# A change to a kernel

A Trainium2 kernel in raw Bass. Each change is traced through the code before it is run; then its result is given, and at the end why.

## The inputs

From the reference program:

~~~python
D_MODEL = 1024
BATCH = 1
SEQ = 512
DEPTH = 1
GRID_W = 64
CTX_LEN = 256
N_MIXERS = 4
EPS = 1e-6
N_MOD = 6
FNET_GROUPS = 4
FNET_GROUP_DIM = D_MODEL // FNET_GROUPS
NA_HEADS = 16
NA_HEAD_DIM = D_MODEL // NA_HEADS
NA_WIN_ROWS = 8
NA_WIN_COLS = 16
SG_CHUNK = 128
SG_GROUPS = 4
SG_DIM = D_MODEL
SG_GROUP_DIM = SG_DIM // SG_GROUPS
ATT_HEADS = 16
ATT_KV_HEADS = 4
ATT_GROUP = ATT_HEADS // ATT_KV_HEADS
ATT_HEAD_DIM = D_MODEL // ATT_HEADS
ATT_Q_BLOCK = 128
ROPE_THETA = 10000.0
FFN_DIM = 2816
FFN_CONV = 3
MIX_WIDTH = D_MODEL
RWKV_WIDTH = MIX_WIDTH // 2
POOL_WIDTH = MIX_WIDTH - RWKV_WIDTH
HEAD_SIZE = 64
N_HEADS = RWKV_WIDTH // HEAD_SIZE
D_DECAY_LORA = max(32, int(round(1.8 * RWKV_WIDTH ** 0.5 / 32)) * 32)
D_AAA_LORA = max(32, int(round(1.8 * RWKV_WIDTH ** 0.5 / 32)) * 32)
D_GATE_LORA = max(32, int(round(0.6 * RWKV_WIDTH ** 0.8 / 32)) * 32)
POOL_WINDOWS = (2, 4, 8, 16)
N_POOL_GROUPS = len(POOL_WINDOWS)
RWKV_COLS = sum(SPLIT_SIZES[:6])
def setup_inputs(seed=0):
    out = dict(first_inputs(seed))
    for name, value in second_inputs(seed + 1).items():
        if name != "x":
            out[name + "_2"] = value
    return out
def setup_inputs(seed=0):
    import zlib
    import numpy as np
    out = dict(_drawn_inputs(seed))
    spreads = {}
    factors = {'b_mod': 4.217,
     'g_norm_mix': 8.0,
     'g_norm_ffn': 7.515,
     'b_ffn_conv': 38.191,
     'w_lora_up_2': 7.835,
     'a0_2': 4.908,
     'ln_b_2': 8.0,
     'k_k_2': 3.08}
    for name, (base, spread) in spreads.items():
        noise = np.random.default_rng([zlib.crc32(name.encode()), seed]).standard_normal(out[name].shape)
        drawn = base * np.exp(spread * noise) if base else spread * noise
        out[name] = jnp.asarray(drawn.astype(out[name].dtype))
    for name, factor in factors.items():
        out[name] = (out[name] * factor).astype(out[name].dtype)
    return out
~~~

## The kernel

This version passes the check below. Parts that the changes do not touch are left out, as marked.

~~~python
from contextlib import ExitStack
import numpy as np
import concourse.bass as bass
from concourse import mybir
P = 128
T = 512
D = 1024
KT = D // P
F = 2816
FT = F // P
TT_ = T // P
FG = 256
# ... lines 13 to 15 left out
RW = 512
HS = 64
PAIRS = RW // P
CH = 64
NCH = T // CH
NCP = NCH // 2
EPS = 1e-6
GN_EPS = 64e-5
L2_EPS = 1e-12
KAPPA = float(np.exp(-0.5))
WINDOWS = (2, 4, 8, 16)
PADW = 16
# ... lines 28 to 35 stand in the diff
NRW = len(IN_SHIFTED)
IN_STARTS_RW = [IN_FIRST[name] + P * p for name, p in IN_SHIFTED]
U_DFT = 0
U_FNET = 1
U_UP0 = U_FNET + KT
# ... lines 41 to 43 left out
U_IN = U_DN1 + FT
U_OUT = U_IN + len(IN_STARTS)
U_UP2 = U_OUT + KT
# ... lines 47 to 49 left out
AHEAD = 3
LOW_PARTS = 4
HALF = T // 2
# ... lines 53 to 57 left out
for _name, _n in (("c", KT), ("b_mod", 6 * KT), ("g_mix", KT), ("g_ffn", KT), ("conv", 3 * FT), ("b_conv", FT),
                  ("g_ffn1", KT), ("g_in", KT), ("mu", len(IN_STARTS_RW)), ("w0", PAIRS), ("a0", PAIRS),
                  ("k_k", PAIRS), ("k_a", PAIRS), ("r_k", PAIRS), ("ln_w", PAIRS), ("ln_b", PAIRS),
# ... lines 61 to 72 left out
    last, turns, res = {}, {}, []
# ... lines 74 to 83 left out
        res.append((n, flag, turns[flag], last.get(n)))
        last[n] = i
    return res
class Buffers:
    def __init__(self, bank, AA, MBR, MK, BT, KT, VT, GH, MT, TT, X, S, RP, OV):
# ... lines 89 to 99 stand in the diff
    return CLEARS.index(name) + 1
def at(steps, pair, name):
# ... lines 102 to 108 stand in the diff
    even, odd, after_even = lane(0), lane(1), closing()
# ... lines 110 to 117 stand in the diff
        next(odd)
    for _ in odd:
        next(after_even, None)
    for _ in after_even:
        pass
def build(nc, a_vec, a_const, a_mask, a_x, a_xt, a_cs, a_wmod, a_w, a_lora, a_pool, out):
# ... lines 124 to 127 left out
    with ExitStack() as ctx:
# ... lines 129 to 200 left out
        rV, rBonus, rG = tiles("rV", 16, 4), tiles("rBonus", 20, 4), tiles("rG", 24, 4)
        pooled = tiles("pooled", 28, 4)
        pk = [tiles(f"pk{p}", n)[:, 0, :] for p, n in enumerate((32, 33, 30, 31))]
        sq = [t[:, 0, :] for t in (tiles("sq0", 34), tiles("sq1", 35), tiles("sq2", 18), tiles("sq3", 19))]
        rt, rkt = tiles("rt", 36, 2), tiles("rkt", 38, 2)
        wa, gx, scan_mask = tiles("wa", 39), tiles("gx", 40), tiles("scan_mask", 41)
# ... lines 207 to 225 left out
        def half_set(n, **places):
            def w(name, shape):
                return view(f"{name}{n}", shape, places[name])
            return Buffers(
# ... lines 230 to 232 left out
                RP=view(f"RP{n}", [P, T], places["MK"] + 8 * T), OV=view(f"OV{n}", [P, T], places["MK"] + 12 * T))
# ... lines 234 to 239 left out
        ps = ctx.enter_context(nc.psum_tensor("ps", [P, 8, T], f32))
# ... lines 241 to 269 left out
        def _(sp):
# ... lines 271 to 335 left out
            for h in range(2):
                for m in range(KT):
                    sp.wait_ge(sem("y_out"), h * KT + m + 1)
                    sp.dma_start(out[m * P:(m + 1) * P, h * HALF:(h + 1) * HALF], act_out[:, m, h * HALF:(h + 1) * HALF]).then_inc(sem("stored"), 16)
            sp.wait_ge(sem("stored"), 16 * 2 * KT)
        @block.gpsimd
        def _(pool):
            def low(u, slot):
                pool.wait_ge(hi_done, u + 1)
                for q in range(LOW_PARTS):
                    c = slice(q * D // LOW_PARTS, (q + 1) * D // LOW_PARTS)
                    ins = nc.gpsimd.tensor_tensor(w_lo[:, slot, c], raw[:, slot, c], w_hi[:, slot, c].bitcast(f32), SUB)
                    ins.then_inc(lo_done if q == LOW_PARTS - 1 else sem("lo_part"), 1)
            def low_through(first, last):
                n = first
                while n % RING and n < last:
                    low(n, n % RING)
                    n += 1
                turns = (last - n) // RING
                if turns > 1:
                    with pool.Fori(0, turns) as i:
                        for j in range(RING):
                            low(i * RING + (n + j), j)
                    n += turns * RING
                while n < last:
                    low(n, n % RING)
                    n += 1
# ... lines 363 to 365 left out
                    pool.wait_ge(s["nx_sq"], m + 1)
                    if m > 1:
                        pool.wait_ge(s["nx_sum"], m - 1)
                    nc.gpsimd.tensor_tensor(sumsq[:, :], sq_buf[:, 0, :] if m == 1 else sumsq[:, :], sq_buf[:, m, :], ADD).then_inc(s["nx_sum"], 1)
            low_through(0, U_UP1 + AHEAD - 1)
# ... lines 371 to 377 stand in the diff
                    n_chain[0] += 1
                    ins.then_inc(sem("pool_chain"), 1)
                    pool.wait_ge(sem("pool_chain"), n_chain[0])
                x = pooled[:, g, :]
                pool.wait_ge(sem("in_read"), IN_ORDER.index(("pool", g)) + 1)
# ... lines 383 to 385 left out
                while k < win:
                    dst = pool_b if src is not pool_b else pool_c
# ... lines 388 to 394 left out
            n_chain = [0]
            def cleared(t):
                nc.gpsimd.memset(t[:, :, :], 0.0).then_inc(sem("cleared"), 1)
            pool.wait_ge(sem("bc_mm"), PAIRS)
            n_chain[0] += 1
# ... lines 400 to 408 stand in the diff
            cleared(sets[0].TT)
            cleared(sets[0].X)
            cleared(sets[0].S)
            cleared(sets[1].X)
            pool.wait_ge(unit_used, U_OUT)
# ... lines 414 to 416 left out
            def pair(p):
                pe_did, ve_did, ac_did, _ = step_waits(pool, p)
                b = sets[p % 2]
                def did(name, ins):
                    n_step[p % 2] += 1
                    assert at(PO_STEPS, p, name) == n_step[p % 2]
                    ins.then_inc(pool_step[p % 2], 1)
# ... lines 424 to 426 left out
                if p >= 2:
                    pool.wait_ge(tensor_step[p % 2], at(PE_STEPS, p - 2, "Wb"))
# ... lines 429 to 436 left out
                for e in (0, 2):
                    r = slice(e * SB, (e + 1) * SB)
                    ins = nc.gpsimd.tensor_copy(b.X[r, :, (e + 1) * SB:(e + 2) * SB], off[r, p * NSYS:(p + 1) * NSYS, :])
# ... lines 440 to 442 left out
                if p == 1:
                    pool.wait_ge(pool_step[1], at(PO_STEPS, 1, "X"))
                    pool.wait_ge(tensor_step[0], at(PE_STEPS, 0, "tV"))
                    pool.wait_ge(tensor_step[1], at(PE_STEPS, 1, "tV"))
                    cleared(sets[1].TT)
                    pool.wait_ge(tensor_step[0], at(PE_STEPS, 0, "K1"))
                    pool.wait_ge(tensor_step[1], at(PE_STEPS, 1, "K1"))
                    cleared(sets[1].S)
                    pool.wait_ge(sem("in_read"), len(IN_ORDER))
# ... lines 452 to 459 left out
            def closing():
                nonlocal u_next
                for name in ("Nb", "Nb", "Nb", f"S{NCH - 2}"):
                    yield
                    pool.wait_ge(tensor_step[1], at(PE_STEPS, PAIRS - 1, name))
# ... lines 465 to 477 left out
        def _(act):
            def after(s, n):
                act.wait_ge(s, n)
            def high(u, slot, turn, first=False):
# ... lines 482 to 484 left out
                nc.scalar.activation(w_hi[:, slot, :], raw[:, slot, :], ACT.Copy).then_inc(hi_done, 1)
# ... lines 486 to 500 left out
            nc.scalar.activation(cs_hi, cs_raw[:, :, :].rearrange("p a b -> p (a b)"), ACT.Copy).then_inc(sem("cs_hi"), 1)
            after(sem("x_rstd"), 1)
            for t in range(TT_):
                nc.scalar.activation(xn_hi[:, t * D:(t + 1) * D], x_tok[:, t, :], ACT.Copy, scale=x_ss[:, t:t + 1]).then_inc(sem("xn_hi"), 1)
            after(sem("cs_lo"), 1)
            for m in range(KT):
                b = 2 * (m % 3)
                after(sem("seq_mm"), m + 1)
                nc.scalar.activation(y_raw[:, m, 0:NCOS], ps[:, b, 0:NCOS], ACT.Copy).then_inc(sem("y_raw"), 1)
                nc.scalar.activation(y_raw[:, m, NCOS:NF], ps[:, b + 1, 0:NSIN], ACT.Copy).then_inc(sem("y_raw"), 1)
            high_n(0)
            after(sem("dc"), 1)
            nc.scalar.activation(y_hi.rearrange("p (m f) -> p m f", f=NF)[:, :, 0], y_dc, ACT.Copy).then_inc(sem("dc_hi"), 1)
            for m in range(KT):
                nc.scalar.activation(y_hi[:, m * NF + 1:(m + 1) * NF], y_raw[:, m, 1:NF], ACT.Copy, scale=gain[:, m:m + 1]).then_inc(sem("y_hi"), 1)
            for t in range(KT):
                after(sem("chan_mm"), t + 1)
                nc.scalar.activation(q_buf[:, t % 2, :], ps[:, 2 * (t % 3) + 1, 0:NSIN], ACT.Copy).then_inc(sem("q_new"), 1)
                after(sem("f_new"), t + 1)
                nc.scalar.activation(act_hi[:, t, :], f_buf[:, t % 2, :], ACT.Copy).then_inc(sem("f_hi"), 1)
# ... lines 521 to 535 left out
            def root(which):
                after(sem("stat"), turn_of(which))
                nc.scalar.activation(rstd[:, :], ps[:, 6, :], ACT.Sqrt, bias=v("eps"), scale=1.0 / D).then_inc(sem("sd"), 1)
            root("x0")
            for m in range(KT):
# ... lines 541 to 545 left out
                nc.scalar.activation(act_hi[:, m, :], a_buf[:, m % 2, :], ACT.Copy).then_inc(sem("a_hi"), 1)
            def ffn(stage, u_up, u_dn):
                s, done = ffn_sems(stage), stage * FT
                def up_pair(i, first):
                    for q in range(2):
# ... lines 551 to 562 left out
                        nc.scalar.activation(hid_hi[:, bass.ds(j * T, T)], g_buf[:, q, :], ACT.Copy).then_inc(s["hid_hi"], 1)
# ... lines 564 to 572 left out
            def next_input(s, m, g):
                after(s["x_new"], m + 1)
                nc.scalar.activation(act_hi[:, m, :], xT[:, m, :], ACT.Copy, scale=v(g, m)).then_inc(s["nx_hi"], 1)
# ... lines 576 to 582 left out
            for m in range(KT):
                after(s0["x_new"], m + 1)
                nc.scalar.activation(act_hi[:, m, :], xT[:, m, :], ACT.Copy, scale=g_both[:, m:m + 1]).then_inc(s0["nx_hi"], 1)
# ... lines 586 to 589 left out
            nc.scalar.activation(sumsq[:, :], ps[:, 6, :], ACT.Sqrt, bias=v("eps"), scale=1.0 / D).then_inc(sem("sd"), 1)
            after(sem("mid_ms"), 1)
            nc.scalar.activation(rstd[:, :], rstd[:, :], ACT.Sqrt).then_inc(sem("sd"), 1)
# ... lines 593 to 597 left out
            def own_share(name, p, dst):
                i = IN_SHIFTED.index((name, p))
                after(sem("in_read"), IN_ORDER.index((name, p)) + 1)
# ... lines 601 to 604 left out
                nc.scalar.activation(dst, pads[:, i % 2, 1:T + 1], ACT.Copy, scale=one_minus_mu[:, i:i + 1]).then_inc(sem("in_part"), 1)
            def in_new(name, p=0):
                after(sem("in_new"), IN_SHIFTED.index((name, p)) + 1)
            def decay_gates(p):
                b = 4 + 2 * (p % 2)
                after(sem("za_mm"), p + 1)
                nc.scalar.activation(rA[:, p, :], ps[:, b, :], ACT.Sigmoid, bias=v("w0", p))
                nc.scalar.activation(rB[:, p, :], ps[:, b + 1, :], ACT.Sigmoid, bias=v("a0", p)).then_inc(sem("za_read"), 1)
            def key_gain(p):
                after(sem("za_read"), p + 1)
                nc.scalar.activation(rBonus[:, p, :], rB[:, p, :], ACT.Identity, bias=one_minus_ka[:, p:p + 1], scale=v("k_a", p)).then_inc(sem("key_gain"), 1)
# ... lines 616 to 621 left out
            def key_square(p):
                in_new("k", p)
                nc.scalar.activation(sq[p], pk[p], ACT.Square, scale=v("k_k", p)).then_inc(sem("sq_ready"), 1)
            def key_norms():
                after(sem("ss_mm"), 1)
                nc.scalar.activation(norms[:, :, :], ps[:, 4, 0:PAIRS * NSYS].rearrange("q (p s) -> q p s", s=NSYS), ACT.Sqrt).then_inc(sem("nr_ready"), 1)
            def widen(p):
                after(sem("nr_inv"), 1)
                nc.scalar.activation(sq[p].rearrange("q (s k) -> q s k", k=HS), norms[:, p, :].unsqueeze(2).to_broadcast([P, NSYS, HS]), ACT.Copy).then_inc(sem("nr_wide"), 1)
            def gate_out(p):
                after(sem("g_mm"), p + 1)
                nc.scalar.activation(rG[:, p, :], ps[:, 6 + p % 2, :], ACT.Copy).then_inc(sem("g_read"), 1)
            def tri_out(p):
                b = 6 - 2 * (p % 2)
                after(sem("tri_mm"), p + 1)
                src = ps[:, b:b + 2, :].rearrange("q b t -> q (b t)").rearrange("q (s t) -> q s t", t=P)
                dst = slice(p * NSYS, (p + 1) * NSYS)
                for e in (0, 2):
                    r = slice(e * SB, (e + 1) * SB)
                    nc.scalar.activation(off[r, dst, :], src[r, :, (e + 1) * SB:(e + 2) * SB], ACT.Copy)
                for e in range(4):
                    r = slice(e * SB, (e + 1) * SB)
                    ins = nc.scalar.activation(tri_g[r, dst, :], src[r, :, e * SB:(e + 1) * SB], ACT.Copy)
                ins.then_inc(sem("tri_read"), 1)
            for i in range(len(IN_STARTS)):
# ... lines 647 to 654 stand in the diff
                    in_new("wa")
                    nc.scalar.activation(wa[0:32, 0, :], wa[0:32, 0, :], ACT.Tanh).then_inc(sem("wa_ready"), 1)
                if i == 1:
                    in_new("gx")
                    nc.scalar.activation(gx[:, 0, :], gx[:, 0, :], ACT.Sigmoid).then_inc(sem("g_in"), 1)
# ... lines 660 to 697 stand in the diff
                b = sets[p % 2]
                def did(name, ins):
                    n_step[p % 2] += 1
                    assert at(AC_STEPS, p, name) == n_step[p % 2], name
                    ins.then_inc(scalar_step[p % 2], 1)
                def copy(name, dst, bank, *pattern, **sizes):
                    pe_did(name)
                    src = ps[:, b.bank + bank, :]
                    did(name, nc.scalar.activation(dst, src.rearrange(*pattern, **sizes) if pattern else src, ACT.Copy))
                copy("tA", b.AA[:, :, :, 0:HS], 0, "q (c h k) -> q c h k", c=NCP, h=2)
                copy("tB", b.BT[:, :], 1)
                copy("tK", b.KT[:, :], 2)
                copy("tV", b.VT[:, :], 3)
# ... lines 711 to 717 stand in the diff
                if p >= 2:
                    act.wait_ge(tensor_step[p % 2], at(PE_STEPS, p - 2, "GHb"))
                for e in range(4):
                    r = slice(e * SB, (e + 1) * SB)
                    ins = nc.scalar.activation(b.TT[r, :, e * SB:(e + 1) * SB], tri_t[r, p * NSYS:(p + 1) * NSYS, :], ACT.Copy)
                did("TT", ins)
                copy("G1a", b.G1[:, 0:2, :, :], 0, "q (c h t) -> q c h t", c=2, h=2)
                yield
                copy("Wa", b.W[:, 0:2, :, :], 2, "q (c h t) -> q c h t", c=2, h=2)
                yield
                copy("GHa", b.GH[:, :, 0:4, :], 0, "q (s g k) -> q g s k", s=4, g=2)
                yield
                copy("OV", b.OV[:, :], 2)
# ... lines 731 to 735 left out
                ve_did("yc")
                did("sq", nc.scalar.activation(rK[:, p, :], rB[:, p, :], ACT.Square))
                yield
                pe_did("var")
                did("sd", nc.scalar.activation(norms[:, p, :], ps[:, b.bank + 1, 0:NSYS], ACT.Sqrt, bias=v("gn_eps"), scale=1.0 / HS))
                yield
                ve_did("inv")
                did("wide", nc.scalar.activation(rK[:, p, :].rearrange("q (s k) -> q s k", k=HS), norms[:, p, :].unsqueeze(2).to_broadcast([P, NSYS, HS]), ACT.Copy))
                yield
                yield
            def mix_hi(p):
                nc.scalar.activation(act_hi[:, p, :], rG[:, p, :], ACT.Copy).then_inc(sem("mix_hi"), 1)
            def pool_hi(g):
                after(sem("pool_mm"), g + 1)
                nc.scalar.activation(act_hi[:, PAIRS + g, :], ps[:, g, :], ACT.Copy, scale=v("pool_scale", g)).then_inc(sem("pool_hi"), 1)
            def closing():
                act.wait_ge(vector_step[0], at(VE_STEPS, PAIRS - 2, "out"))
                mix_hi(0)
                act.wait_ge(vector_step[1], at(VE_STEPS, PAIRS - 3, "out"))
# ... lines 755 to 762 left out
                act.wait_ge(tensor_step[1], at(PE_STEPS, PAIRS - 1, "OV"))
# ... lines 764 to 768 left out
                act.wait_ge(vector_step[1], at(VE_STEPS, PAIRS - 1, "Y"))
                high_n(U_OUT + RING - 1)
            in_turns(pair, closing)
            act.wait_ge(vector_step[1], at(VE_STEPS, PAIRS - 1, "out"))
# ... lines 773 to 775 left out
            def x2_high(m):
                after(sem("act_free"), m + 1)
                after(sem("x2_new"), m + 1)
                nc.scalar.activation(act_hi[:, m, :], xT[:, m, :], ACT.Copy, scale=v("g_ffn2", m)).then_inc(sem("x2_hi"), 1)
# ... lines 780 to 793 left out
            def y_widen(h):
                after(sem("y_inv"), h + 1)
                nc.scalar.activation(y_wide[:, h, :, :], norms[:, h, 0:2].unsqueeze(2).to_broadcast([P, 2, P]), ACT.Copy).then_inc(sem("y_wide"), 1)
# ... lines 797 to 809 left out
        def _(ve):
            after = ve.wait_ge
            count = {}
            def chain(ins, name=None):
                s = v_chain if name is None else sem(name)
# ... lines 815 to 901 left out
            def inverse(which, name=None):
                after(sem("sd"), turn_of(which))
# ... lines 904 to 915 left out
            def ffn(stage, u_up):
# ... lines 917 to 950 left out
                if stage == 1:
                    ve.wait_ge(sem("sd"), turn_of("f0"))
# ... lines 953 to 958 left out
            def next_x(stage, scale, g):
# ... lines 960 to 980 left out
                if stage == 0:
# ... lines 982 to 986 left out
                    after(sem("sd"), turn_of("f0"))
# ... lines 988 to 990 left out
                    after(sem("sd"), turn_of("mid"))
# ... lines 992 to 1005 left out
            def normed(name, p):
                i, u = IN_SHIFTED.index((name, p)), IN_ORDER.index((name, p))
                after(unit_used, U_IN + u + 1)
                tt(pads[:, i % 2, 1:T + 1], ps[:, u % 4, :], rstd[:, :], MUL, "in_read")
            def shifted(name, p, dst):
                i = IN_SHIFTED.index((name, p))
                after(sem("in_part"), i + 1)
                stt(dst, pads[:, i % 2, 0:T], v("mu", i), dst, MUL, ADD, "in_new")
# ... lines 1014 to 1017 left out
            def key(p):
                after(sem("key_gain"), p + 1)
                tt(rBonus[:, p, :], rBonus[:, p, :], pk[p], MUL)
            def key_norms():
                after(sem("nr_ready"), 1)
                tsc(norms[:, :, :], norms[:, :, :], L2_EPS, None, MAX, ALU.bypass)
                chain(nc.vector.reciprocal(norms[:, :, :], norms[:, :, :]), "nr_inv")
            def key_unit(p):
                after(sem("bc_mm"), p + 1)
                stt(pk[p], pk[p], v("k_k", p), ps[:, 4 + p, :], MUL, MUL, "bc_read")
            def removal(p):
                after(sem("exps"), 2 * p + 2)
                stt(rA[:, p, :], pk[p], -1.0, rA[:, p, :], MUL, MUL)
                tt(pk[p], pk[p], rB[:, p, :], MUL)
                tt(rB[:, p, :], pk[p], rK[:, p, :], MUL, "removed")
            def receptance(p):
                if p >= 2:
                    after(sem("bonus_mm"), p - 1)
                stt(rkt[:, p % 2, :], rt[:, p % 2, :], v("r_k", p), rBonus[:, p, :], MUL, MUL, "rk_ready")
                after(sem("exps"), 2 * p + 2)
                tt(rR[:, p, :], rt[:, p % 2, :], rR[:, p, :], MUL, "r_used")
            def bonus(p):
                after(sem("bonus_mm"), p + 1)
                after(sem("key_in"), p + 1)
                tt(rBonus[:, p, :], ps[:, (6, 7, 4, 5)[p], :], rV[:, p, :], MUL, "prep")
            def pool_input(g):
                i = IN_ORDER.index(("pool", g))
                after(unit_used, U_IN + i + 1)
                tt(pooled[:, g, :], ps[:, i % 4, :], rstd[:, :], MUL, "in_read")
            def triangles():
                after(sem("tri_read"), PAIRS)
                chain(nc.vector.transpose(tri_m[:, :, :], tri_g[:, :, :].rearrange("p n t -> p t n")))
                after(sem("tri_unit"), 1)
                after(sem("g_mm"), PAIRS)
                yield
                for u in range(SB - 1):
                    n_t, n_s = SB - 1 - u, u + 1
                    prod = tri_p[:, 0:n_t * n_s].rearrange("p (t s) -> p t s", s=n_s)
                    tt(prod, tri_x[:, u:u + 1, 0:n_s].to_broadcast([P, n_t, n_s]), tri_m[:, u + 1:SB, u:u + 1].to_broadcast([P, n_t, n_s]), MUL)
                    rows = tri_x[:, u + 1:SB, 0:n_s]
                    tt(rows, rows, prod, ADD)
                    yield
                chain(nc.vector.transpose(tri_t[:, :, :].rearrange("p n t -> p t n"), tri_x[:, :, :]), "tri_done")
            solve = triangles()
            def solve_steps(n):
# ... lines 1063 to 1115 stand in the diff
                def did(name, ins):
                    n_step[p % 2] += 1
                    assert at(VE_STEPS, p, name) == n_step[p % 2], name
# ... lines 1119 to 1127 stand in the diff
                for h, name in enumerate(("LRa", "LRb")):
                    pe_did("LR")
                    did(name, nc.vector.tensor_tensor(b.MBR[:, :, h, :], bank(h).rearrange("q (c t) -> q c t", t=P), mask_incl.unsqueeze(1).to_broadcast([P, NCP, P]), MUL))
                def keys(k, banks):
                    for h in range(2):
                        pe_did(f"K{k}")
                        did(f"K{k}{'ab'[h]}", nc.vector.tensor_tensor(
# ... lines 1135 to 1145 stand in the diff
                yield
                pe_did("Wb")
                did("Wb", nc.vector.tensor_copy(b.W[:, 2:4, :, :], bank(3).rearrange("q (c h t) -> q c h t", c=2, h=2)))
                yield
                pe_did("GHb")
                did("GHb", nc.vector.tensor_copy(b.GH[:, :, 4:8, :], bank(1).rearrange("q (s g k) -> q g s k", s=4, g=2)))
                yield
                pe_did("RP")
                did("RP", nc.vector.tensor_tensor(b.RP[:, :], bank(3), rR[:, p, :], ADD))
                yield
                heads = [(slice(h * HS, (h + 1) * HS)) for h in range(2)]
                for half, k, odd in (("a", 0, 0), ("b", 1, 1)):
                    pe_did(f"MT{half}")
                    after(sem("cleared"), cleared_through(f"MT{p % 2}"))
                    for r in heads:
                        ins = nc.vector.tensor_tensor(b.MT[r, odd:NCH:2, r], bank(k)[r, :].rearrange("q (c t) -> q c t", t=P)[:, :, r],
                                                      ident[r, r].unsqueeze(1).to_broadcast([HS, NCP, HS]), ADD)
                        if r is heads[0]:
                            ins.then_inc(sem("n_chain"), 1)
                    did(f"MT{half}", ins)
                for half, k, odd in (("a", 3, 0), ("b", 2, 1)):
                    pe_did(f"N{half}")
                    after(sem("cleared"), cleared_through(f"S{p % 2}"))
                    for r in heads:
                        ins = nc.vector.tensor_tensor(b.S[r, odd:NCH:2, r], bank(k)[r, :].rearrange("q (c t) -> q c t", t=P)[:, :, r],
                                                      pchunk[r, p, odd:NCH:2].unsqueeze(2).to_broadcast([HS, NCP, HS]), MUL)
                        if r is heads[0]:
                            ins.then_inc(sem("n_chain"), 1)
                    did(f"N{half}", ins)
                yield
                for c in range(1, NCH - 1):
                    pe_did(f"S{c}")
# ... lines 1178 to 1184 left out
                did("Y", nc.vector.tensor_tensor(y[:, CH:T], bank(3)[:, CH:T], b.OV[:, CH:T], ADD))
                yield
                pe_did("mean")
                ve_did("Y")
                did("yc", nc.vector.scalar_tensor_tensor(y, bank(0), -1.0 / HS, y, MUL, ADD))
                yield
                ac_did("sd")
                did("inv", nc.vector.reciprocal(norms[:, p, :], norms[:, p, :]))
                yield
                pe_did("bc")
                did("yn", nc.vector.scalar_tensor_tensor(y, y, v("ln_w", p), bank(2), MUL, MUL))
                yield
                ve_did("yn")
                stt(y, y, v("ln_b", p), rBonus[:, p, :], ADD, ADD)
                did("out", nc.vector.tensor_tensor(rG[:, p, :], y, rG[:, p, :], MUL))
# ... lines 1200 to 1203 left out
            def pool_lo(g):
                after(sem("pool_hi"), g + 1)
                stt(act_lo[:, PAIRS + g, :], ps[:, g, :], v("pool_scale", g), act_hi[:, PAIRS + g, :].bitcast(f32), MUL, SUB, "pool_lo")
            def closing():
# ... lines 1208 to 1211 left out
                mix_lo(2)
                pool_lo(0)
                yield
                pool_lo(1)
                pool_lo(2)
# ... lines 1217 to 1223 stand in the diff
                tt(xT[:, m, :], ps[:, m % 4, :], xT[:, m, :], ADD, "x2_new")
            def x2_sum(m):
                after(sem("x2_sq"), m + 1)
                tt(sumsq[:, :], sumsq[:, :], sq_buf[:, m, :], ADD, "x2_sum")
            def x2_low(m):
# ... lines 1229 to 1242 left out
            def x_out(h, m):
                x = slice(h * HALF, (h + 1) * HALF)
# ... lines 1245 to 1249 left out
            def y_tile(h, m):
                x = slice(h * HALF, (h + 1) * HALF)
                after(sem("y_bc"), h + 1)
                after(s2["x_new"], h * KT + m + 1)
                nc.vector.scalar_tensor_tensor(act_out[:, m, x], xT[:, m, x], v("g_last", m), ps[:, 1 + h, 0:HALF], MUL, MUL).then_inc(sem("y_out"), 1)
# ... lines 1255 to 1271 left out
        def _(pe):
# ... lines 1273 to 1437 left out
            def decay_product(p):
# ... lines 1439 to 1445 left out
                nc.tensor.matmul(ps[:, b + 1, :], lora[:, 1, cols], wa[:, 0, :], start=True, stop=True).then_inc(sem("za_mm"), 1)
            def gate_product(p):
                after(sem("g_in"), 1)
                after(sem("za_read"), PAIRS)
                if p > 1:
                    after(sem("g_read"), p - 1)
                nc.tensor.matmul(ps[:, 6 + p % 2, :], g_lora[:, p * P:(p + 1) * P], gx[:, 0, :], start=True, stop=True).then_inc(sem("g_mm"), 1)
            def key_sums():
                after(sem("za_read"), PAIRS - 1)
                for p in range(PAIRS):
                    after(sem("sq_ready"), p + 1)
                    for t in range(TT_):
                        last = nc.tensor.matmul(ps[:, 4, p * NSYS + 2 * t:p * NSYS + 2 * t + 2], sq[p][:, t * P:(t + 1) * P], bones[:, 0:P:HS], start=True, stop=True)
                last.then_inc(sem("ss_mm"), 1)
            def key_scale(p):
                after(sem("nr_wide"), p + 1)
                if p >= 2:
                    after(sem("g_read"), p + 1)
                for t in range(TT_):
                    last = nc.tensor.matmul(ps[:, 4 + p, t * P:(t + 1) * P], sq[p][:, t * P:(t + 1) * P], ident, start=True, stop=True)
                last.then_inc(sem("bc_mm"), 1)
            def triangle_grams(p):
                b = 6 - 2 * (p % 2)
                after(sem("removed"), p + 1)
                after(sem("bc_read"), PAIRS)
                if p >= 2:
                    after(sem("tri_read"), p - 1)
                for c in range(NCP):
                    for h in range(2):
                        r, cols = slice(h * HS, (h + 1) * HS), slice(c * P, (c + 1) * P)
                        last = nc.tensor.matmul(ps[:, b + h, cols], rB[r, p, cols], rA[r, p, cols], start=True, stop=True)
                last.then_inc(sem("tri_mm"), 1)
            def bonus_product(p):
                after(sem("rk_ready"), p + 1)
# ... lines 1480 to 1514 stand in the diff
                if i >= 4:
                    after(sem("in_read"), i - 3)
                unit_by_output(U_IN + i, (U_IN + i) % RING, i % 4, s1["nx_lo"] if i == 0 else None)
                if i == 0:
# ... lines 1519 to 1522 left out
            def pair(p):
                _, ve_did, ac_did, po_did = step_waits(pe, p)
                b = sets[p % 2]
                def did(name, ins):
                    n_step[p % 2] += 1
                    assert at(PE_STEPS, p, name) == n_step[p % 2], name
                    ins.then_inc(tensor_step[p % 2], 1)
                def bank(k):
                    return ps[:, b.bank + k, :]
                for k, (name, src) in enumerate((("tA", rA), ("tB", rB), ("tK", rK), ("tV", rV))):
                    if p >= 2:
                        steps, names, read = ((vector_step, VE_STEPS, "yc"), (scalar_step, AC_STEPS, "sd"), (vector_step, VE_STEPS, "yn"), (vector_step, VE_STEPS, "Y"))[k]
# ... lines 1535 to 1537 left out
                    if name == "tK":
                        after(sem("key_in"), p + 1)
                    for c in range(NCP):
                        cols = slice(c * P, (c + 1) * P)
                        last = nc.tensor.transpose(bank(k)[:, cols], src[:, p, cols], ident)
                    did(name, last)
                yield
                ac_did("tB")
                for c in range(NCP):
                    for h in range(2):
                        r, cols = slice(h * HS, (h + 1) * HS), slice(c * P, (c + 1) * P)
                        last = nc.tensor.matmul(bank(h)[:, cols], rB[r, p, cols], rR[r, p, cols], start=True, stop=True)
                did("LR", last)
                def keys(k, banks):
                    for c in (2 * k, 2 * k + 1):
                        for h in range(2):
                            r, cols = slice(h * HS, (h + 1) * HS), slice(c * P, (c + 1) * P)
                            last = nc.tensor.matmul(bank(banks + h)[:, (c % 2) * 2 * P:(c % 2 + 1) * 2 * P], rK[r, p, cols], rAR[r, :, p, cols], start=True, stop=True)
                    did(f"K{k}", last)
                ac_did("tV")
                keys(0, 2)
# ... lines 1559 to 1576 stand in the diff
                yield
                po_did("X")
                for k, half in enumerate("ab"):
                    (ac_did if half == "a" else ve_did)(f"G1{half}")
                    for c, h, o in systems(half):
                        last = nc.tensor.matmul(bank(2 + k)[:, o], b.X[:, h * NCP + c, :], b.G1[:, c, h, :], start=True, stop=True)
                    did(f"W{half}", last)
                yield
                for k, half in enumerate("ab"):
                    (ac_did if half == "a" else ve_did)(f"W{half}")
                    for c, h, o in systems(half):
                        last = nc.tensor.matmul(bank(k)[:, o], b.TT[:, h * NCP + c, :], b.W[:, c, h, :], start=False, stop=True, skip_group_check=True)
                    did(f"GH{half}", last)
                yield
                ac_did("GHa")
                ve_did("GHb")
                for c in range(NCP):
                    for h in range(2):
                        r = slice(h * HS, (h + 1) * HS)
                        last = nc.tensor.matmul(ps[r, b.bank + 3, c * P:(c + 1) * P], b.GH[:, 0, 2 * c + h, :], b.MBR[:, c, h, :], start=True, stop=True)
                did("RP", last)
                for c in range(NCP):
                    for h in range(2):
                        r, o = slice(h * HS, (h + 1) * HS), slice(c * P, (c + 1) * P)
                        nc.tensor.matmul(ps[r, b.bank + 2, o], b.GH[:, 1, 2 * c + h, :], b.MBR[:, c, h, :], start=True, stop=False)
                        last = nc.tensor.matmul(ps[r, b.bank + 2, o], b.VT[:, c * P + h * HS:c * P + (h + 1) * HS], b.MK[:, 0, c, h, :], start=False, stop=True)
                did("OV", last)
                yield
                for half, k, odd in (("a", 0, 0), ("b", 1, 1)):
# ... lines 1606 to 1647 left out
            def out_block(m, k, start, stop):
# ... lines 1649 to 1655 left out
                if m == 0:
                    after(*((sem("mix_lo"), k + 1) if k < PAIRS else (sem("pool_lo"), k - PAIRS + 1)))
# ... lines 1658 to 1662 left out
            def closing():
                after(sem("pooled"), len(WINDOWS))
                pe.wait_ge(vector_step[0], at(VE_STEPS, PAIRS - 2, "out"))
# ... lines 1666 to 1751 left out
~~~

## The check

Each version is built for the chip and then run in the instruction-level simulator with its race detector on. The run must end, and the outputs must be finite and agree with the reference within bounds. A version can fail by a data race, a semaphore race, a deadlock, NaN or inf, wrong values, a read of memory that it has not written, or a refusal by the build. The simulator fills memory that was never written with NaN and refuses most reads of bytes that still belong to an earlier tile. The race detector takes semaphore waits and drains, with what follows from them, as order. Queue order serves between TensorE's matmuls and transposes, except in the row-tile case below; on another engine it does not order a compute instruction's write after an earlier compute instruction's read, whatever the distance. It also counts as data races, when nothing orders them, two engines on one PSUM bank and 32-partition quadrant, reads included; two matmuls from different row tiles of one tiling mode into one bank and quadrant; and two Pool instructions in which different Q7 cores both read or both write the same 16 partitions, the cores being counted from each operand's start partition. A wait on an engine's compute instruction covers its earlier compute instructions. Most reads of SBUF or PSUM bytes last written under another tensor's name are refused, padding included.

## Change 1, to the kernel above

~~~diff
--- before.py
+++ after.py
@@ -28,8 +28,8 @@
 LEVELS = ()
 SB = 32
 NSYS = 2 * NCP
-IN_ORDER = [("wa", 0), ("gx", 0), ("k", 0), ("k", 1), ("pool", 0), ("k", 2), ("k", 3), ("pool", 1), ("r", 0), ("v", 0), ("r", 1), ("v", 1),
-            ("r", 2), ("v", 2), ("r", 3), ("v", 3), ("pool", 2), ("pool", 3)]
+IN_ORDER = [("wa", 0), ("gx", 0), ("k", 0), ("k", 1), ("k", 2), ("k", 3), ("v", 0), ("v", 1), ("r", 0), ("r", 1), ("pool", 0), ("r", 2),
+            ("r", 3), ("v", 2), ("v", 3), ("pool", 1), ("pool", 2), ("pool", 3)]
 IN_FIRST = {"wa": 1536, "gx": 1600, "k": 512, "r": 0, "v": 1024, "pool": 1696}
 IN_STARTS = [IN_FIRST[name] + P * p for name, p in IN_ORDER]
 IN_SHIFTED = [unit for unit in IN_ORDER if unit[0] != "pool"]
@@ -89,11 +89,11 @@
         self.bank, self.AA, self.MBR, self.MK, self.BT, self.KT, self.VT = bank, AA, MBR, MK, BT, KT, VT
         self.GH, self.MT, self.TT, self.X, self.S, self.RP, self.OV = GH, MT, TT, X, S, RP, OV
         self.G1, self.W = MK[:, 1, :, :, :], AA
-PE_STEPS = (["tA", "tB", "tK", "tV", "LR", "K0", "K1", "AV", "G1a", "G1b", "Wa", "Wb", "GHa", "GHb", "RP", "OV", "MTa", "MTb", "Na", "Nb"]
+PE_STEPS = (["tA", "tB", "tK", "tV", "LR", "K0", "K1", "AVa", "AVb", "G1a", "G1b", "Wa", "Wb", "GHa", "GHb", "RP", "OV", "MTa", "MTb", "Na", "Nb"]
             + [f"S{c}" for c in range(1, NCH - 1)] + ["Y", "mean", "var", "bc"])
-VE_STEPS = (["LRa", "LRb", "K0a", "K0b", "K1a", "K1b", "G1b", "Wb", "GHb", "RP", "MTa", "MTb", "Na", "Nb"]
+VE_STEPS = (["LRa", "LRb", "K0a", "K0b", "K1a", "K1b", "AVb", "G1b", "Wb", "GHb", "RP", "MTa", "MTb", "Na", "Nb"]
             + [f"S{c}" for c in range(1, NCH - 1)] + ["Y", "yc", "inv", "yn", "out"])
-AC_STEPS = ["tA", "tB", "tK", "tV", "AV", "TT", "G1a", "Wa", "GHa", "OV", "sq", "sd", "wide"]
+AC_STEPS = ["tA", "tB", "tK", "tV", "AVa", "TT", "G1a", "Wa", "GHa", "OV", "sq", "sd", "wide"]
 PO_STEPS = ["X"]
 CLEARS = ("TT0", "X0", "S0", "X1", "MT0", "MT1", "TT1", "S1")
 def cleared_through(name):
@@ -102,7 +102,7 @@
     return pair // 2 * len(steps) + steps.index(name) + 1
 LAG = 10
 AHEAD_OF_SOLVE = 4
-def in_turns(pair_program, closing, between=None):
+def in_turns(pair_program, closing):
     def lane(q):
         for p in range(q, PAIRS, 2):
             yield from pair_program(p)
@@ -110,8 +110,6 @@
     for first in (even, odd):
         for _ in range(AHEAD_OF_SOLVE):
             next(first)
-    if between is not None:
-        between()
     for _ in range(LAG):
         next(even)
     for _ in even:
@@ -371,7 +369,7 @@
             sum_squares(0)
             low_through(U_UP1 + AHEAD - 1, U_IN + AHEAD - 1)
             sum_squares(1)
-            low_through(U_IN + AHEAD - 1, U_OUT)
+            low_through(U_IN + AHEAD - 1, U_IN + 12)
             u_next = U_OUT
             def pooling(g, win):
                 def step(ins):
@@ -400,9 +398,11 @@
             nc.gpsimd.memset(tri_x[:, :, :], 0.0).then_inc(sem("pool_chain"), 1)
             pool.wait_ge(sem("pool_chain"), n_chain[0])
             nc.gpsimd.memset(tri_x[:, :, :].rearrange("p t s -> p (t s)")[:, 0:SB * SB:SB + 1], 1.0).then_inc(sem("tri_unit"), 1)
+            low_through(U_IN + 12, U_IN + 15)
             for p in range(PAIRS):
                 pool.wait_ge(sem("removed"), p + 1)
                 nc.gpsimd.tensor_tensor(rK[:, p, :], rBonus[:, p, :], rK[:, p, :], MUL).then_inc(sem("key_in"), 1)
+            low_through(U_IN + 15, U_OUT)
             pool.wait_ge(sem("r_used"), PAIRS)
             pool.wait_ge(sem("in_new"), NRW)
             pool.wait_ge(sem("bonus_mm"), PAIRS)
@@ -647,8 +647,29 @@
                 if U_IN + i + AHEAD < U_OUT:
                     high_n(U_IN + i + AHEAD)
                 name, p = IN_ORDER[i]
+                if i == 3:
+                    decay_gates(0)
+                    decay_gates(1)
+                if i == 4:
+                    decay_gates(2)
+                    decay_gates(3)
+                if i == 5:
+                    gate_out(0)
+                    gate_out(1)
+                if i == 6:
+                    gate_out(2)
+                    gate_out(3)
+                    key_square(3)
                 if i == 7:
-                    key_square(3)
+                    key_norms()
+                    for q in range(PAIRS):
+                        widen(q)
+                if i == 11:
+                    tri_out(0)
+                    tri_out(1)
+                if i == 12:
+                    tri_out(2)
+                    tri_out(3)
                 if name != "pool":
                     own_share(name, p, {"wa": wa[:, 0, :], "gx": gx[:, 0, :], "k": pk[p], "r": rt[:, p % 2, :], "v": rV[:, p, :]}[name])
                 if i == 0:
@@ -660,38 +681,16 @@
                 if i == 3:
                     key_square(0)
                 if i == 4:
-                    decay_gates(0)
-                    decay_gates(1)
+                    for q in range(PAIRS):
+                        key_gain(q)
                     key_square(1)
                 if i == 5:
-                    decay_gates(2)
-                    decay_gates(3)
-                    for q in range(PAIRS):
-                        key_gain(q)
-                if i == 6:
                     key_square(2)
                     exponentials(0)
                     exponentials(1)
-                if i == 7:
+                if i == 6:
                     exponentials(2)
                     exponentials(3)
-                    gate_out(0)
-                    gate_out(1)
-                if i == 8:
-                    key_norms()
-                    widen(0)
-                    widen(1)
-                if i == 9:
-                    gate_out(2)
-                    gate_out(3)
-                    widen(2)
-                    widen(3)
-                if i == 12:
-                    tri_out(0)
-                    tri_out(1)
-                if i == 13:
-                    tri_out(2)
-                    tri_out(3)
             n_step = [0, 0]
             def pair(p):
                 pe_did, ve_did, ac_did, po_did = step_waits(act, p)
@@ -711,7 +710,8 @@
                 yield
                 yield
                 yield
-                copy("AV", b.AA[:, :, :, HS:P], 2, "q (c h k) -> q c h k", c=NCP, h=2)
+                pe_did("AVa")
+                did("AVa", nc.scalar.activation(b.AA[:, 0:2, :, HS:P], ps[:, b.bank + 2, 0:HALF].rearrange("q (c h k) -> q c h k", c=2, h=2), ACT.Copy))
                 yield
                 act.wait_ge(sem("tri_done"), 1)
                 act.wait_ge(sem("cleared"), cleared_through(f"TT{p % 2}"))
@@ -1063,53 +1063,47 @@
                 for _ in range(n):
                     next(solve, None)
             for i, (name, p) in enumerate(IN_ORDER):
-                if name == "pool":
-                    pool_input(p)
-                else:
-                    normed(name, p)
-                    if i == 12:
-                        removal(3)
-                        receptance(0)
-                    shifted(name, p, {"wa": wa[:, 0, :], "gx": gx[:, 0, :], "k": pk[p], "r": rt[:, p % 2, :], "v": rV[:, p, :]}[name])
-                if i == 4:
+                if i == 3:
                     decay(0)
                     decay(1)
                 if i == 5:
                     decay(2)
                     decay(3)
-                if i == 6:
+                if i == 7:
+                    key_norms()
+                if i == 9:
+                    for q in range(PAIRS):
+                        key_unit(q)
+                if name == "pool":
+                    pool_input(p)
+                else:
+                    normed(name, p)
+                    if i == 11:
+                        receptance(1)
+                    shifted(name, p, {"wa": wa[:, 0, :], "gx": gx[:, 0, :], "k": pk[p], "r": rt[:, p % 2, :], "v": rV[:, p, :]}[name])
+                if i == 5:
                     key(0)
                     key(1)
-                if i == 7:
                     key(2)
+                if i == 6:
                     key(3)
-                if i == 8:
-                    key_norms()
+                if i == 9:
+                    removal(0)
+                    removal(1)
                 if i == 10:
-                    for q in range(PAIRS):
-                        key_unit(q)
-                    removal(0)
-                if i == 11:
-                    removal(1)
+                    receptance(0)
                     removal(2)
+                    removal(3)
                 if i == 13:
-                    receptance(1)
-                if i == 14:
-                    solve_steps(4)
-                if i == 15:
+                    receptance(2)
+                    receptance(3)
+                    solve_steps(5)
+                if i >= 14:
                     solve_steps(6)
-                if i == 16:
-                    receptance(2)
-                    solve_steps(4)
-                if i == 17:
-                    receptance(3)
-                    solve_steps(4)
             after(unit_used, U_OUT)
             ve.sem_inc(sem("in_done"), 1)
             after(sem("loaded_masks"), 16)
             n_step = [0, 0]
-            def after_ahead():
-                solve_steps(SB)
             def pair(p):
                 pe_did, ve_did, ac_did, po_did = step_waits(ve, p)
                 b = sets[p % 2]
@@ -1119,9 +1113,8 @@
                     ins.then_inc(vector_step[p % 2], 1)
                 def bank(k, n=1):
                     return ps[:, b.bank + k, :]
-                if p < 2:
-                    solve_steps(5)
                 if p == 0:
+                    solve_steps(SB)
                     for q in range(PAIRS):
                         bonus(q)
                 yield
@@ -1135,11 +1128,11 @@
                             b.MK[:, ::-1, 2 * k:2 * k + 2, h, :].rearrange("q g c t -> q c g t"), bank(banks + h).rearrange("q (c g t) -> q c g t", c=2, g=2),
                             mask2.unsqueeze(1).to_broadcast([P, 2, 2, P]), MUL))
                 keys(0, 2)
-                if p < 2:
-                    solve_steps(2)
                 yield
                 keys(1, 0)
                 yield
+                pe_did("AVb")
+                did("AVb", nc.vector.tensor_copy(b.AA[:, 2:4, :, HS:P], ps[:, b.bank + 3, 0:HALF].rearrange("q (c h k) -> q c h k", c=2, h=2)))
                 yield
                 pe_did("G1b")
                 did("G1b", nc.vector.tensor_copy(b.G1[:, 2:4, :, :], bank(1).rearrange("q (c h t) -> q c h t", c=2, h=2)))
@@ -1217,7 +1210,7 @@
                 yield
                 ve.wait_ge(tensor_step[1], at(PE_STEPS, PAIRS - 1, "Nb"))
                 pool_lo(3)
-            in_turns(pair, closing, after_ahead)
+            in_turns(pair, closing)
             mix_lo(PAIRS - 1)
             def x2_new(m):
                 after(unit_used, U_OUT + m + 1)
@@ -1480,35 +1473,33 @@
                 after(sem("tri_read"), 3 + p // 2)
                 nc.tensor.matmul(ps[:, (6, 7, 4, 5)[p], :], bones, rkt[:, p % 2, :], start=True, stop=True).then_inc(sem("bonus_mm"), 1)
             def small_products(i):
-                if i == 3:
+                if i == 2:
                     decay_product(0)
                     decay_product(1)
-                if i == 4:
+                if i == 3:
                     decay_product(2)
                     decay_product(3)
-                if i == 6:
+                if i == 4:
                     gate_product(0)
                     gate_product(1)
-                if i == 8:
-                    key_sums()
+                if i == 5:
                     gate_product(2)
                     gate_product(3)
-                if i == 9:
-                    key_scale(0)
-                    key_scale(1)
+                if i == 6:
+                    key_sums()
+                if i == 8:
+                    for p in range(PAIRS):
+                        key_scale(p)
                 if i == 10:
-                    key_scale(2)
-                    key_scale(3)
-                if i == 12:
                     triangle_grams(0)
                     triangle_grams(1)
-                if i == 13:
+                if i == 11:
                     triangle_grams(2)
                     triangle_grams(3)
-                if i == 15:
+                if i == 13:
                     bonus_product(0)
                     bonus_product(1)
-                if i == 17:
+                if i == 15:
                     bonus_product(2)
                     bonus_product(3)
             for i in range(len(IN_STARTS)):
@@ -1559,18 +1550,24 @@
                 yield
                 ve_did("LRb")
                 keys(1, 0)
+                def values(half):
+                    for c in (0, 1) if half == "a" else (2, 3):
+                        for h in range(2):
+                            last = nc.tensor.matmul(bank(2 + c // 2)[:, (c % 2 * 2 + h) * HS:(c % 2 * 2 + h + 1) * HS], b.MK[:, 1, c, h, :], b.VT[:, c * P + h * HS:c * P + (h + 1) * HS], start=True, stop=True)
+                    did(f"AV{half}", last)
+                ve_did("K0b")
+                values("a")
                 yield
                 ve_did("K1b")
-                for c in range(NCP):
-                    for h in range(2):
-                        last = nc.tensor.matmul(bank(2)[:, (2 * c + h) * HS:(2 * c + h + 1) * HS], b.MK[:, 1, c, h, :], b.VT[:, c * P + h * HS:c * P + (h + 1) * HS], start=True, stop=True)
-                did("AV", last)
+                values("b")
                 yield
                 def systems(half):
                     c0 = 0 if half == "a" else 2
                     return [(c, h, slice(((c - c0) * 2 + h) * P, ((c - c0) * 2 + h + 1) * P)) for c in (c0, c0 + 1) for h in range(2)]
                 ac_did("TT")
                 for k, half in enumerate("ab"):
+                    if half == "b":
+                        ve_did("AVb")
                     for c, h, o in systems(half):
                         last = nc.tensor.matmul(bank(k)[:, o], b.TT[:, h * NCP + c, :], b.AA[:, c, h, :], start=o.start == 0, stop=True, skip_group_check=o.start > 0)
                     did(f"G1{half}", last)
~~~

### Trace

1. Hunks in diff order:
   - `IN_ORDER`: the v tiles move up to positions 6, 7, 13, 14. The r tiles sit at 8, 9, 11, 12 and pool at 10, 15, 16, 17.
   - Step lists: PE `AV` becomes `AVa`, `AVb`; VE gains `AVb`; ACT has `AVa`.
   - `in_turns` loses `between`.
   - Pool splits `low_through(U_IN + AHEAD - 1, U_OUT)` at U_IN+12 and U_IN+15, around the `tri_x` clears and the `key_in` products.
   - ACT reorders decay, gate, norm and tri work, partly ahead of `own_share`.
   - ACT `AVa` reads half of bank 2.
   - VE reorders the input work and does the whole solve at the start of pair 0.
   - VE `AVb` reads bank 3.
   - PE `small_products` shifts earlier.
   - PE splits AV over banks 2 and 3, and G1b waits for `AVb`.

2. Could Pool's split starve PE? Pool stops after low U_IN+11 and waits `bc_mm` 4. PE's `key_scale` is at i=8, after unit 8, so it needs lows only to U_IN+8. `low_through(U_IN + 12, U_IN + 15)` needs `hi_done` through U_IN+14. ACT makes that at i=11, first in the trip. Pool then waits `removed` 4, which VE gives at i=10, and only then makes lows 15 to 17. PE first needs low 15 at i=15. No cycle appears.

3. Early chain, i=0 to 6. PE i=2 `decay_product(0)`, `(1)` follow the wa tile of i=0. ACT i=3 reads them before `own_share`, and VE's `decay(0)` stands ahead of `normed` there. PE i=3 issues products 2 and 3; ACT reads them at i=4, so `za_read` reaches 4.
   PE i=4 `gate_product(0)` waits `g_in` (ACT i=1) and `za_read` 4. ACT i=5 reads the gates, which frees `gate_product(2)` (waits `g_read` 1) at PE i=5. ACT i=6 reads gates 2 and 3. `key_square(3)` waits for k3's `in_new`, which VE gives at i=5. The printed waits resolve in order. The bodies of `decay` and `exponentials` are left out.

4. Norm chain. PE i=6 `key_sums` waits `sq_ready` 4, given by ACT before its i=6 `own_share`, and `za_read` 3 protects bank 4. At ACT i=7, `key_norms` feeds `nr_ready`; VE i=7, before `normed`, gives `nr_inv`; ACT then widens all four. VE reaches i=7 because ACT's i=6 `own_share` needs nothing from it beyond `in_read` 7. PE i=8 `key_scale(2)`, `(3)` wait `g_read` 3 and 4, protecting banks 6 and 7. VE i=9 `key_unit` waits `bc_mm`. This closes.

5. Do the shared tiles survive the new order? `sq2`, `sq3` are tiles 18, 19, also `rV[2]`, `rV[3]`. v0 and v1 at i=6, 7 use 16, 17; v2 and v3 come at i=13, 14. Before them ACT has waited `tri_mm` at i=11, a PE step later than `key_scale`, so the last `sq` reads are ordered.
   `pk[2]`, `pk[3]` are tiles 30, 31, also `pooled[2]`, `pooled[3]`. Pool inputs 2 and 3 are at i=16, 17, after the `pk` reads in `removal(2)` and `removal(3)` at VE i=10. `rkt[1]` is tile 39, also `wa`. `receptance(1)` at i=11 follows `exps` and earlier waits that imply the decay products were read.

6. Are `key` and `removal` still in value order? `key(0..2)` run after the i=5 shift with k0 to k2 at i=2, 3, 4; `key(3)` at i=6 follows k3 at 5. `key_gain` is issued at ACT i=4. `key_unit`, which overwrites `pk`, comes only at i=9. Values are unchanged.

7. Triangles. PE i=10 grams 0, 1 need `bc_read` 4 and `removed` 2, both VE i=9. PE i=11 grams 2, 3 need `removed` 4 (VE i=10) and `tri_read` 1, 2 (ACT i=11, before `own_share`). ACT i=12 reads 2, 3. Banks 6,7 / 4,5 alternate under these waits. Where `tri_g` and `off` are placed is left out.

8. Receptance. `rt` has two slots: r2 is shared out at i=11, r3 at i=12. `receptance(0)` is issued at VE i=10 and `receptance(1)` at i=11, between `normed` and `shifted`. So a wait on `r_used`, if the left-out part of `own_share` has one, is satisfiable before VE waits `in_part`. `receptance(2)`, `(3)` at VE i=13 wait `bonus_mm` 1 and 2. PE i=13 gives both after unit 13, needing `rk_ready` 2 and `tri_read` 3. `bonus_product(2)`, `(3)` at i=15 need `rk_ready` 4 and `tri_read` 4. No cycle.

9. Solve: 5 steps at i=13, then 6 each at i=14 to 17, make 29. The first waits `tri_read` 4, `tri_unit` and `g_mm` 4, all available. `solve_steps(SB)` in pair 0 exhausts it before `bonus`, giving `tri_done`; nothing it awaits depends on the pairs.

10. Step orders. PE: K1, then `values("a")`, then `values("b")`, matching `"K1", "AVa", "AVb"`. VE: K1a, K1b, `AVb`, `G1b` match. ACT: tV, `AVa`, TT match. Four `next` calls carry VE, ACT and PE through the AV stage and stop before G1/TT, so ACT does not stop at `tri_done` before lane 1 starts.

11. AV operands: `AVa` reads `MK[:, 1]` c=0,1, written by K0a and K0b; `ve_did("K0b")` covers both and also VE's reads of banks 2 and 3. Columns are (c%2·2+h)·64, so 0 to 255, equal to `0:HALF`. `AVb` waits K1b for c=2,3 and goes to bank 3. ACT reads bank 2 while PE writes bank 3, so no bank is shared. The `start=True` matmuls cover disjoint columns without accumulation; the Trainium skill says that flag clears bits, not data.

12. Could G1 or W overtake these copies? G1a waits ACT `TT`, which covers tA and `AVa`; G1b adds `ve_did("AVb")`. Bank 2 is rewritten by Wa only after ACT G1a, later than `AVa`; bank 3 by Wb after VE G1b, later than `AVb`. G1 overwrites `MK[:, 1]` only after PE's G1 step, past both AV reads. For p=2, `AVb` rewrites AA, which is W of pair 0; its wait on PE `AVb` follows that pair's GHb read. `AVb` on VE and `AVa` on ACT write disjoint parts of AA.

13. Any left-out reference to the name `AV` cannot be judged. The riskiest new access is VE's copy of bank 3 into AA beside ACT's copy of bank 2. It is closed by `pe_did("AVb")` before it and `ve_did("AVb")` before G1b. No printed line leads to a failure, so a pass is forecast; the residual risk is the hidden aliasing of gates and v tiles written earlier.

Verdict before the run: it passes the check (chance of passing: 79 in 100).

### Result

The version passed the check. It also gave the right result on a Trainium2 chip.

## Why change 1 passed

A near version failed with a data race:

~~~text
PsumBankConflict: PSUM bank conflict (core 0): PE WRITE(ps) and the earlier Activation READ(ps) both use PSUM bank 2, partitions 0-31, and nothing orders them: the earlier instruction is Activation instruction #467 and engine PE is only synchronized with Activation instructions through #466.
Prior Instruction I-1681 : ACT Activation wait:S[tensor_step0]>=8 out=[dt.float32@AA0_119_set+64:[[1024, 128], [128, 4], [1, 64]]] in=[dt.float32@ps_set+1024:[[4096, 128], [1, 256]], 0, 1, 0] func=ActivationFunctionType.Copy  update:S[scalar_step0]++1
[cut]
~~~

From that version to this one:

~~~diff
--- before.py
+++ after.py
@@ -1133,5 +1133,5 @@
                 yield
                 pe_did("AVb")
-                did("AVb", nc.vector.tensor_copy(b.AA[:, 2:4, :, HS:P], ps[:, b.bank + 2, HALF:T].rearrange("q (c h k) -> q c h k", c=2, h=2)))
+                did("AVb", nc.vector.tensor_copy(b.AA[:, 2:4, :, HS:P], ps[:, b.bank + 3, 0:HALF].rearrange("q (c h k) -> q c h k", c=2, h=2)))
                 yield
                 pe_did("G1b")
@@ -1554,5 +1554,5 @@
                     for c in (0, 1) if half == "a" else (2, 3):
                         for h in range(2):
-                            last = nc.tensor.matmul(bank(2)[:, (2 * c + h) * HS:(2 * c + h + 1) * HS], b.MK[:, 1, c, h, :], b.VT[:, c * P + h * HS:c * P + (h + 1) * HS], start=True, stop=True)
+                            last = nc.tensor.matmul(bank(2 + c // 2)[:, (c % 2 * 2 + h) * HS:(c % 2 * 2 + h + 1) * HS], b.MK[:, 1, c, h, :], b.VT[:, c * P + h * HS:c * P + (h + 1) * HS], start=True, stop=True)
                     did(f"AV{half}", last)
                 ve_did("K0b")
~~~

The fragile place is AV split into two halves that two engines copy out. ACT's `AVa` copy may still be reading `ps[:, b.bank + 2, 0:HALF]` when PE runs `values("b")`, because before it PE waits only for VE: `ve_did("K1b")`. No ACT wait stands there.

The line that keeps it right is `bank(2 + c // 2)`: c = 2, 3 go to bank 3, so PE's write and ACT's read share no bank. `AVb` reads bank 3 to match.

The near version kept `bank(2)` and columns (2c+h)·64, that is 256 to 511, while ACT read columns 0 to 255. The columns were disjoint, yet the message reports a PE write against the Activation read of bank 2. The read is printed: `tensor_step0` >= 8 is `AVa`, and `ps_set+1024` with 256 elements is the first half of bank 2. PE was ordered only through #466, one short of #467. The PE instruction is not printed; likely it is a matmul of `values("b")`.

The rule is in the check's description, and the Trainium skill's PSUM page has it too: two engines on one bank and 32-partition quadrant collide, whatever the columns, unless something orders them. Bank 3 is free by then: `ve_did("K0b")` covers VE's last read of it. The near version on a chip: not run.

The trace in hindsight. The forecast was right. Step 11 decided it with "ACT reads bank 2 while PE writes bank 3", the point the near version got wrong; step 12 soundly closed the later reuse of banks 2 and 3.

Step 1 is false in "does the whole solve at the start of pair 0". The input loop makes 5 + 4·6 = 29 of the generator's 33 `next` calls, leaving 4 for pair 0; step 9 has the 29 right. Step 1 is also wrong that all the v tiles move up: `("v", 2)` stood at position 13 before the change too.

Steps 2 to 5 and 8 rest partly on left-out lines: where `small_products` is called, and the bodies of `decay`, `exponentials` and part of `own_share`. The pass settles, for the simulator, the doubts about hidden aliasing and a leftover `AV` name; the correct chip run is separate evidence.

To carry over. When one PSUM result is split so that two engines copy out the halves, check that the matmuls of the second half write another bank than the one the first copy may still be reading, or wait for that copy; disjoint columns of one bank and quadrant are not enough.
